# Two-layer diffusion transformer: gated recurrences, windowed attention with sinks, convolutional FFN

A Trainium2 kernel in Tile, and a series of changes to it. Each change is traced through the code, then its result is given.

For each of two layers `mixers` projects the normed input, runs the recurrent branches and windowed attention, `project_out` adds the result to `xl` and, in layer 0, `xc`, and `ffn` follows. The projection and FFN matmuls run as three products of hi and lo halves on TensorE into PSUM rings `a` (2 tiles) and `b` (4 tiles), with ScalarE and VectorE evacuating and SBUF tiles drawn from rings such as `h4`, `h2`, `wr` and `wd`. The adaLN modulation `mod` is computed by `ada_gen` generators, all but the first kept in `adas`; `ada_load` brings one block of `ada_w` and `ada_mm` multiplies it, in between the projections, attention steps and `up` calls. Semaphores and slots are handed out by the scheduler, and `InOrder` adds ordering edges between instructions of one engine.

## The inputs

The reference program's inputs, by name, type and shape:

~~~text
x: float32 [1, 1024, 1024]
c: float32 [1, 1024]
ctx: float32 [1, 256, 1024]
c_ctx: float32 [1024]
ada_w: float32 [2, 1024, 6144]
ada_b: float32 [2, 6144]
norm_mix_g: float32 [2, 1024]
norm_ffn_g: float32 [2, 1024]
w_in: float32 [2, 1024, 2560]
hg_lb_raw: float32 [2, 256]
hg_norm_g: float32 [2, 256]
att_sink: float32 [2, 8]
lru_conv_w: float32 [2, 4, 256]
lru_conv_b: float32 [2, 256]
lru_w_r: float32 [2, 2, 4, 64, 64]
lru_b_r: float32 [2, 2, 256]
lru_w_i: float32 [2, 2, 4, 64, 64]
lru_b_i: float32 [2, 2, 256]
lru_lambda: float32 [2, 2, 256]
w_out: float32 [2, 1024, 1024]
ffn_w_up: float32 [2, 1024, 5632]
ffn_conv_w: float32 [2, 3, 5632]
ffn_conv_b: float32 [2, 5632]
ffn_w_down: float32 [2, 2816, 1024]
final_norm_g: float32 [1024]
~~~

## The kernel

This version passes the check below. Parts that the changes do not touch are left out, as marked.

~~~python
from contextlib import ExitStack
import numpy as np
import concourse.bass as bass
import concourse.tile as tile
from concourse import mybir
from concourse._compat import with_exitstack
F32 = mybir.dt.float32
F32R = mybir.dt.float32r
BF16 = mybir.dt.bfloat16
U8 = mybir.dt.uint8
AF = mybir.ActivationFunctionType
ALU = mybir.AluOpType
PSUM = bass.MemoryType.PSUM
DRAM = bass.MemoryType.DRAM
P = 128
D = 1024
KT = 8
T = 1024
C = 256
TT = T + C
DEPTH = 2
EPS = 1e-6
DFF = 2816
NF = DFF // P
INW = 2816
O_Q, O_FF, O_FB, O_I, O_G = 0, 256, 512, 768, 1024
O_AQ, O_AK, O_AV, O_LX, O_LY = 1280, 1792, 1920, 2048, 2304
N4, N2, N1 = 33, 8, 25
def _consts():
# ... lines 30 to 39 left out
    diag = np.tile(s[:, None] == t[None, :], (1, 2)).astype(np.float32)
# ... lines 41 to 45 left out
    lv = np.tile(lv, (1, 1, 2)).astype(np.float32)
    inv = (np.float32(10000.0) ** (-np.arange(16, dtype=np.float32) / np.float32(16))).astype(np.float32)
    r = np.repeat(np.arange(T // 64, dtype=np.float32), 64)
    col = np.tile(np.arange(64, dtype=np.float32), T // 64)
    ang = np.concatenate([r[:, None] * inv, col[:, None] * inv], 1).astype(np.float32)
    ang = np.tile(ang, (1, 4)).T.astype(np.float64)
    cs = np.stack([np.cos(ang), np.sin(ang)], 1).astype(np.float32)
    return {"cf": cf, "lv": lv, "cs": np.ascontiguousarray(cs)}
PE_ENGINE = mybir.EngineType.PE
ACT_ENGINE = mybir.EngineType.Activation
POOL_ENGINE = mybir.EngineType.Pool
SP_ENGINE = mybir.EngineType.SP
LN_EXP = "natural_log_exp_and_others"
class InOrder:
    def __init__(self, tc, engine):
        self.tc, self.engine, self.last = tc, engine, None
    def __enter__(self):
        self.n0 = len(self.tc.nc.cur_bb.bb.instructions)
    def __exit__(self, *a):
        dep = mybir.DependencyInfo(mybir.DependencyClass.NoSync, mybir.DependencyReason.DATA)
        for i in self.tc.nc.cur_bb.bb.instructions[self.n0:]:
            if i.engine == self.engine:
                if self.last is not None:
                    self.tc.add_manual_dep(i, self.last, dep, reason="order")
                self.last = i.name
@with_exitstack
def tile_dit(ctx: ExitStack, tc: tile.TileContext, x, c, ctxt, c_ctx, ada_w, ada_b, norm_mix_g, norm_ffn_g,
# ... lines 73 to 76 left out
    V, S, G, PE = nc.vector, nc.scalar, nc.gpsimd, nc.tensor
    mult, add, sub = ALU.mult, ALU.add, ALU.subtract
    const = ctx.enter_context(tc.tile_pool(name="const", bufs=1))
    gp = ctx.enter_context(tc.tile_pool(name="gp", bufs=1))
    pp = ctx.enter_context(tc.tile_pool(name="pp", bufs=2, space=PSUM))
    dp = ctx.enter_context(tc.tile_pool(name="dp", bufs=1, space=DRAM))
    def ps(name):
        return pp.tile([P, 1024], F32, tag="a", name=name, bufs=2)
    def pb1(name):
        return pp.tile([P, 512], F32, tag="b", name=name, bufs=4)
    def L(name, dt=F32):
        return gp.tile([P, 1024], dt, tag="h4", name=name, bufs=N4)
    def H2(name, dt=F32):
        return gp.tile([P, 512], dt, tag="h2", name=name, bufs=N2)
    def X(name, dt=F32):
        return gp.tile([P, C], dt, tag="h1", name=name, bufs=N1)
    def wtile(tag, name, dt, bufs=2):
        return gp.tile([P, 1024], dt, tag=tag, name=name, bufs=bufs)
    def tiny(name, shape, bufs):
        return gp.tile(shape, F32, tag=name, name=name, bufs=bufs)
    def tap(name, ap):
        if dbg is not None and name in dbg:
            G.dma_start(out=dbg[name], in_=ap)
    cft = const.tile([P, 896], F32, name="cft")
# ... lines 101 to 104 left out
    def pack(items, dma=None):
# ... lines 106 to 113 left out
        ct = const.tile([P, n], F32, name="col_" + items[0][0])
# ... lines 115 to 119 left out
    def rv(a, s_):
        return a.rearrange(s_, p=P)
    late = InOrder(tc, SP_ENGINE)
    rts = []
    def load_x(t_):
        r = len(rts)
        rts.append(t_)
        with late:
            nc.sync.dma_start(out=t_, in_=x[0, r * P:(r + 1) * P, :] if r < 8 else ctxt[0, (r - 8) * P:(r - 7) * P, :])
# ... lines 129 to 131 left out
    def first():
        return sact if boot[0] else ExitStack()
    pack([("c", rv(c, "b (k p) -> (b k) p")), ("cc", rv(c_ctx, "(k p) -> k p")),
          ("ada_b", rv(ada_b, "l (k p) -> (l k) p")), ("nm", rv(norm_mix_g, "l (k p) -> (l k) p"))], S.dma_start)
    cl = const.tile([P, KT, 32], F32, name="cl")
# ... lines 137 to 141 left out
    mod = [const.tile([P, 48, 2], F32, name=f"mod{l}") for l in range(DEPTH)]
    def ada_gen(l, t, al, order=None):
        pt = pb1("ada")
        def load(i):
            wr = al()
            c0 = t * 2048 + i % 2 * 1024
            with order or ExitStack():
                nc.sync.dma_start(out=wr, in_=ada_w[l, i // 2 * P:(i // 2 + 1) * P, c0:c0 + 1024])
            return wr
        for i in range(2 * KT):
            k = i // 2
            wr = load(i)
            yield
            for j in range(2):
                q = 2 * (i % 2) + j
                PE.matmul(out=pt[32 * q:32 * q + 32, 0:512], lhsT=cl[:, k, :], rhs=wr[:, j * 512:(j + 1) * 512],
                          start=(k == 0), stop=(k == KT - 1), tile_position=(0, 32 * q))
            if i < 2 * KT - 1:
                yield
        ev = H2("adaev")
        with first():
            S.copy(out=ev, in_=pt[:, 0:512])
        pt = pb1("adat")
        for q4 in range(4):
            PE.transpose(out=pt[:, q4 * P:(q4 + 1) * P], in_=ev[:, q4 * P:(q4 + 1) * P], identity=ident)
        src = pt.rearrange("p (q j r) -> p j q r", q=4, j=4)[:, :, :, 0:2]
        b = rows["ada_b"][:, l * 48 + t * 16:l * 48 + t * 16 + 16]
        m_ = mod[l][:, t * 16:(t + 1) * 16, :].rearrange("p (j q) s -> p j q s", j=4)
        V.tensor_tensor(out=m_, in0=src,
                        in1=b.rearrange("p (j q) -> p j q", j=4).unsqueeze(3).to_broadcast([P, 4, 4, 2]), op=add)
        yield "end"
    acol = {}
    def ada_fin(l, which):
        g = rows["nm"] if which == 0 else rows["nf"]
        a = const.tile([P, 2, KT], F32, name=f"acol{l}{which}")
        b0 = 8 + 24 * which
        for s_ in range(2):
            V.scalar_tensor_tensor(out=a[:, s_, :], in0=mod[l][:, b0:b0 + 8, s_], scalar=1.0,
                                   in1=g[:, l * 8:l * 8 + 8], op0=add, op1=mult)
        acol[l, which] = a
    epsc = const.tile([P, 1], F32, name="epsc")
    G.memset(epsc, EPS)
    def rsqrt(o, tmp, v, order):
        with order:
            S.preload_act_table_set(LN_EXP)
            S.activation(out=o, in_=v, func=AF.Ln, bias=epsc)
            S.activation(out=o, in_=o, func=AF.Exp, scale=-0.5)
        S.activation(out=tmp, in_=o, func=AF.Square)
        V.scalar_tensor_tensor(out=tmp, in0=v, scalar=EPS, in1=tmp, op0=add, op1=mult)
        V.tensor_scalar(out=tmp, in0=tmp, scalar1=-0.5, scalar2=1.5, op0=mult, op1=add)
        V.tensor_tensor(out=o, in0=o, in1=tmp, op=mult)
    def rms(ms, n, order=None):
        s_, o, t = (ms[:, i, 0:n] for i in range(3))
        with order or InOrder(tc, ACT_ENGINE):
            if order is None:
                S.preload_act_table_set(LN_EXP)
            S.activation(out=o, in_=s_, func=AF.Ln, scale=1.0 / D, bias=epsc)
            S.activation(out=o, in_=o, func=AF.Exp, scale=-0.5)
        V.tensor_scalar(out=s_, in0=s_, scalar1=1.0 / D, scalar2=EPS, op0=mult, op1=add)
        V.tensor_tensor(out=t, in0=o, in1=o, op=mult)
        V.tensor_tensor(out=t, in0=t, in1=s_, op=mult)
        V.tensor_scalar(out=t, in0=t, scalar1=-0.5, scalar2=1.5, op0=mult, op1=add)
        V.tensor_tensor(out=o, in0=o, in1=t, op=mult)
# ... lines 205 to 218 left out
    def norm_block(xs, hi, lo, sl, l, which, s_):
        w = sl.stop - sl.start
        rs = []
        def step(k):
            A_ = acol[l, which][:, s_, k:k + 1]
            B_ = mod[l][:, 24 * which + k, s_:s_ + 1]
            hm = H2("hm")[:, 0:w]
            V.scalar_tensor_tensor(out=hm, in0=xs[k][:, sl], scalar=A_, in1=rs[0], op0=mult, op1=mult)
            S.activation(out=hi[k][:, sl], in_=hm, func=AF.Identity, bias=B_)
            V.scalar_tensor_tensor(out=lo[k][:, sl], in0=hm, scalar=B_, in1=hi[k][:, sl].bitcast(F32), op0=add, op1=sub)
        return [lambda: rs.append(rstd_of([a[:, sl] for a in xs], w))] + [lambda k=k: step(k) for k in range(KT)]
    def run(steps, n=1000):
        while n > 0 and steps:
            steps.pop(0)()
            n -= 1
    B0, B1, BC = slice(0, 512), slice(512, 1024), slice(0, C)
    def new_h(mk, pre):
        return [mk(f"{pre}h{k}", F32R) for k in range(KT)], [mk(f"{pre}l{k}", F32R) for k in range(KT)]
    def split(hi, lo, raw, eng=V):
        with first():
            S.copy(out=hi, in_=raw)
        eng.tensor_tensor(out=lo, in0=raw, in1=hi.bitcast(F32), op=sub)
    def k8(t_):
        return t_.rearrange("p (k f) -> p k f", k=KT)
    def load_w(*srcs, ring="wr"):
        raw = wtile(ring, "wr", F32, 1)
        for ks, psl, fs, a in srcs:
            nc.sync.dma_start(out=k8(raw)[psl, ks, fs], in_=a)
        hi = wtile("wh", "wh", F32R)
        lo = wtile("wl", "wl", F32R)
        split(hi, lo, raw)
        return [k8(hi)[:, k, :] for k in range(KT)], [k8(lo)[:, k, :] for k in range(KT)]
    ALL = slice(None)
    def w_cols(w2, c0, n=P):
        return w2[:, c0:c0 + n].rearrange("(k p) f -> p k f", p=P)
    def mm3(o, wh, wl, hh, hl):
        nk = len(wh)
        for k in range(nk):
            for pi in range(3):
                PE.matmul(out=o, lhsT=wl[k] if pi == 2 else wh[k], rhs=hl[k] if pi == 1 else hh[k],
                          start=(k == 0 and pi == 0), stop=(k == nk - 1 and pi == 2))
    def cut(h, sl):
        return [a[:, sl] for a in h[0]], [a[:, sl] for a in h[1]]
    xpark = [dp.tile([P, KT, T], F32, name=f"xpark{i}") for i in range(DEPTH)]
    cpark = dp.tile([P, KT, C], F32, name="cpark")
    adas = []
    loaded = [False]
    def ada_load():
        if adas and not loaded[0]:
            next(adas[0])
            loaded[0] = True
    def ada_mm():
        if loaded[0]:
            loaded[0] = False
            if next(adas[0], "end") == "end":
                adas.pop(0)
    def ada_step():
        ada_mm()
        ada_load()
    onec = const.tile([P, P], F32, name="onec")
    G.memset(onec, 1.0)
    xl = [L(f"x{k}") for k in range(KT)]
    xc = [X(f"xc{k}") for k in range(KT)]
    jk = ps("jk")
    rss = []
    def take_x(r0, n, dst, sl):
        ms = tiny("xst", [P, 3, 4], 3)
        for r in range(n):
            with sact:
                S.activation(out=jk, in_=rts[r0 + r], func=AF.Square, accum_out=ms[:, 0, r:r + 1])
        rms(ms, n, sact)
        dg = H2("dg")[:, 0:n * P]
        for r in range(n):
            V.tensor_scalar(out=dg[:, r * P:(r + 1) * P], in0=ident, scalar1=ms[:, 1, r:r + 1], scalar2=None, op0=mult)
        for k in range(KT):
            pt = pb1("xt")
            for r in range(n):
                PE.transpose(out=pt[:, r * P:(r + 1) * P], in_=rts[r0 + r][:, k * P:(k + 1) * P], identity=ident)
            with sact:
                (S.copy if k % 2 else V.tensor_copy)(out=dst[k][:, sl], in_=pt[:, 0:n * P])
        pr_ = pb1("rsb")[:, 0:n * P]
        PE.matmul(out=pr_, lhsT=onec, rhs=dg, start=True, stop=True)
        rs = H2("rsb")[:, 0:n * P]
        with sact:
            S.copy(out=rs, in_=pr_)
        rss.append(rs)
    def first_h(*a):
        with sdve if a[1] is None else ExitStack():
            first_h_(*a)
    def first_h_(h, xs, sl, off, rs, s_):
        for k in range(KT):
# ... lines 310 to 316 left out
            A_, B_ = acol[0, 0][:, s_, k:k + 1], mod[0][:, k, s_:s_ + 1]
            hm = H2("hm")[:, 0:sl.stop - sl.start]
            V.scalar_tensor_tensor(out=hm, in0=xs[k][:, sl], scalar=A_, in1=rs[:, sl.start - off:sl.stop - off], op0=mult, op1=mult)
            with sact:
                S.activation(out=h[0][k][:, sl], in_=hm, func=AF.Identity, bias=B_)
            V.scalar_tensor_tensor(out=h[1][k][:, sl], in0=hm, scalar=B_, in1=h[0][k][:, sl].bitcast(F32), op0=add, op1=sub)
    for _ in range(4):
        load_x(L("ld"))
    first_ada = ada_gen(0, 0, lambda: L("aw"), late)
    take_x(0, 4, xl, B0)
    xn = [[X(f"n{k}") for k in range(KT)] for _ in range(2)]
    take_x(4, 4, xl, B1)
    for i in range(2):
        for k in range(KT):
            b = slice(i * C, (i + 1) * C)
            V.tensor_tensor(out=xn[i][k], in0=xl[k][:, b], in1=rss[0][:, b], op=mult)
    for i, _ in enumerate(first_ada):
        if i == 24:
            load_x(L("ld"))
            load_x(L("ld"))
            take_x(8, 2, xc, BC)
    ada_fin(0, 0)
    def load_iv(W, order):
        o_ = []
        for k0 in range(0, KT, 2):
            r_ = wtile(("wr", "wd", "wh", "wl")[k0 // 2], "ivr", F32, (1, 1, 2, 2)[k0 // 2])
            hl_ = (L("ivh", F32R), L("ivl", F32R)) if k0 else (wtile("wh", "ivh", F32R), wtile("wl", "ivl", F32R))
            raw, hi, lo = (f_[:, 0:768].rearrange("p (k f) -> p k f", k=2) for f_ in (r_, *hl_))
            rows_ = W[k0 * P:(k0 + 2) * P]
            with order:
                nc.sync.dma_start(out=raw[:, :, 0:256], in_=rows_[:, O_I:O_I + 256].rearrange("(k p) f -> p k f", p=P))
                nc.sync.dma_start(out=raw[:, :, 256:384], in_=rows_[:, O_AV:O_AV + P].rearrange("(k p) f -> p k f", p=P))
            split(hi, lo, raw, G if boot[0] and k0 % 4 else V)
            o_ += [(hi[:, i, :], lo[:, i, :]) for i in range(2)]
        return o_, raw
    wiv0, last_raw = load_iv(w_in[0], late)
# ... lines 353 to 357 left out
    def ada_tile():
        aring[1] += 1
        return wtile(aring[0][aring[1] % len(aring[0])], "aw", F32, 1)
# ... lines 361 to 367 left out
    def start_h(i):
        if i < 2:
            first_h(hl, xl, slice(512 + i * 256, 768 + i * 256), 512, rss[1], 0)
        else:
            first_h(hc, xc, BC, 0, rss[2], 1)
    def start_rest():
        with late:
            nc.sync.dma_start(out=cft[:, P:896], in_=cf[:, P:896])
        lvt = const.tile([P, 6, P], U8, name="lvt")
        lvf = wtile("wd", "lvf", F32, 1)[:, 0:768].rearrange("p (a b) -> p a b", a=6)
        sink = const.tile([P, DEPTH, 8], F32, name="sink")
# ... lines 379 to 381 left out
        bft = const.tile([P, 3, P], BF16, name="bft")
# ... lines 383 to 386 left out
        nsink = const.tile([P, DEPTH, 8], F32, name="nsink")
# ... lines 388 to 400 left out
        lbt = const.tile([P, 6, 2], F32, name="lbt")
# ... lines 402 to 411 left out
        lam = const.tile([P, 5, 8], F32, name="lam")
# ... lines 413 to 424 left out
    UN = ((0, C), (C, 512), (C + 512, 512))
    KVN = ({c_: c_ + 1 for c_ in range(9)}, {1: 0, 0: 9, **{c_: c_ - 1 for c_ in range(3, 10)}})
    def hsl(hd):
        return slice(64 * hd, 64 * hd + 64)
    def vw(t_, off, dims):
        return bass.AP(t_.tensor, t_.offset + off, [list(t_.ap[0])] + [list(d) for d in dims])
    def sel(t_, m, w, q0, n):
        return vw(t_, q0, [(2 * m, n // (2 * m)), (w + m, 2), (1, m)])
    def mixers(l, hl, hc, steps):
        want = l < DEPTH - 1
        W = w_in[l]
        pre = []
        def proj(srcs, lat=True, cx=True):
            wh, wl = pre.pop() if pre else load_w(*srcs)
            pl = pc = None
            if lat:
                pl = ps("pl")
                for b in (B0, B1):
                    mm3(pl[:, b], wh, wl, *cut(hl, b))
                    ada_step()
            if cx:
                pc = pb1("pc")[:, 0:C]
                mm3(pc, wh, wl, *cut(hc, BC))
            return pl, pc
        def pr(c0, **kw):
            return proj([(ALL, ALL, ALL, w_cols(W, c0))], **kw)
        wiv = wiv0 if l == 0 else load_iv(W, ExitStack())[0]
        it = [H2("itc"), L("it1"), L("it2")]
        it = [a.rearrange("p (c f) -> p c f", f=256) for a in it]
        vtl, vtc = L("vt").rearrange("p (c f) -> p c f", f=P), X("vtc").rearrange("p (c f) -> p c f", f=P)
        def vt(ch):
            return vtc[:, ch, :] if ch < 2 else vtl[:, ch - 2, :]
        for ch in list(range(2, 10)) + [0, 1]:
            hh, t0 = (hc, ch * P) if ch < 2 else (hl, (ch - 2) * P)
            po = pb1("iv")
            for k in range(KT):
                for pi in range(3):
                    PE.matmul(out=po[:, 0:384], lhsT=hh[1 if pi == 1 else 0][k][:, t0:t0 + P],
                              rhs=wiv[k][1 if pi == 2 else 0], start=(k == 0 and pi == 0), stop=(k == 7 and pi == 2))
            with first():
# ... lines 465 to 475 left out
        def hg_in(p):
            fk = L("FKc").rearrange("p (a t) -> p a t", a=4)
            F2 = [fk[:, 0:2, :]] + [L("F2").rearrange("p (d t) -> p d t", d=2) for _ in range(2)]
            K2 = [fk[:, 2:4, :]] + [L("K2").rearrange("p (d t) -> p d t", d=2) for _ in range(2)]
            def srcs_of(pl, pc):
                return [pc, pl[:, B0], pl[:, B1]]
            for d, o_ in ((0, O_FF), (1, O_FB)):
# ... lines 483 to 510 left out
            def ST(d, ch):
                return STc[:, d, ch, :] if ch < 2 else STl[:, d, ch - 2, :]
# ... lines 513 to 604 left out
            def dec(d, ch):
                g = 0 if ch < 2 else 1 + (ch - 2) // 4
                ci = ch - UN[g][0] // P
                return Tc[g][:, d, ci:ci + 1]
# ... lines 609 to 624 left out
        ypl = dp.tile([P, 4, T], F32, name=f"ypl{l}")
        ypc = dp.tile([P, 4, C], F32, name=f"ypc{l}")
# ... lines 627 to 658 left out
        def act(**kw):
            with order:
                S.activation(**kw)
        for p in range(2):
            pl, pc = pr(O_LX + p * P)
            def cw(j):
                i = (l * 4 + j) * 2 + p
                return rows["lcw"][:, i:i + 1]
# ... lines 667 to 676 left out
            R_, I_, H_, A_ = {}, {}, {}, {}
# ... lines 678 to 719 left out
        qsp = dp.tile([P, 10, 8, P], F32, name=f"qsp{l}")
# ... lines 721 to 723 left out
        def roped(pl, b):
            a = H2("ra")
            S.copy(out=a, in_=pl)
            pr_ = pb1("rot")
            PE.matmul(out=pr_, lhsT=rot, rhs=a, start=True, stop=True)
            t2, r = H2("rb"), H2("rc")
            V.tensor_tensor(out=t2, in0=pr_, in1=snt[:, b], op=mult)
            G.tensor_tensor(out=r, in0=a, in1=cst[:, b], op=mult)
            V.tensor_tensor(out=r, in0=r, in1=t2, op=add)
            return r
        KH, KL = [[None] * 2 for _ in range(2)], [[None] * 2 for _ in range(2)]
        kc = L("kc", F32R).rearrange("p (a t) -> p a t", a=4)
        for kv in range(2):
            KH[kv], KL[kv] = [kc[:, kv, :], L("kh", F32R)], [kc[:, 2 + kv, :], L("kl", F32R)]
        def keys(pl, pc):
            for si, b, r in ((0, BC, pc), (1, B0, None), (1, B1, None)):
                if si:
                    r = roped(pl[:, b], b)
                for kv in range(2):
                    kh, kl, s_, o_ = KH[kv][si][:, b], KL[kv][si][:, b], hsl(kv), hsl(1 - kv)
                    S.copy(out=kh[s_], in_=r[s_])
                    V.tensor_tensor(out=kl[s_], in0=r[s_], in1=kh[s_].bitcast(F32), op=sub)
                    S.copy(out=kh[o_], in_=kh[s_].bitcast(F32))
                    S.copy(out=kl[o_], in_=kl[s_].bitcast(F32))
        def queries(j, p0, p1, pc):
            for q0, b, mk, r in ((0, BC, X, pc), (2, B0, H2, p0), (6, B1, H2, p1)):
                if r is None:
                    continue
                if q0:
                    r = roped(r, b)
                hi, lo = mk("qh", F32R), mk("ql", F32R)
                S.mul(out=hi, in_=r, mul=-0.125)
                V.scalar_tensor_tensor(out=lo, in0=r, scalar=-0.125, in1=hi.bitcast(F32), op0=mult, op1=sub)
                for hd in range(2):
                    for half, src in ((0, hi), (1, lo)):
                        nc.sync.dma_start(out=qsp[hsl(half), q0:q0 + (4 if q0 else 2), 2 * j + hd, :],
                                          in_=src.bitcast(F32)[hsl(hd)].rearrange("p (b t) -> p b t", t=P))
        def q_proj(j):
            pl, pc = pr(O_AQ + j * P, cx=want)
            return pl[:, B0], pl[:, B1], pc
        def q_parts(j, outs):
            wh, wl = load_w((ALL, ALL, ALL, w_cols(W, O_AQ + j * P)))
            for hh, b in ((hl, B0), (hl, B1)) + (((hc, BC),) if want else ()):
                o = pb1("q")[:, 0:b.stop - b.start]
                outs.append(o)
                hi, lo = cut(hh, b)
                for k in range(KT):
                    for pi in range(3):
                        PE.matmul(out=o, lhsT=wl[k] if pi == 2 else wh[k], rhs=lo[k] if pi == 1 else hi[k],
                                  start=(k == 0 and pi == 0), stop=(k == KT - 1 and pi == 2))
                    if k % 2:
                        yield
        ya = {}
        def att_keys(qb):
            return [] if qb < 2 else list(range(max(2, qb - 1), min(10, qb + 2)))
        order, porder = InOrder(tc, PE_ENGINE), InOrder(tc, POOL_ENGINE)
        grp = [(2, 0), (3, 0), (2, 1), (3, 1)]
        for qb in (0, 4, 5, 1, 6, 7, 8, 9) if want else range(4, 10):
            grp += [(qb, 0), (qb, 1)]
        qts, sts, pbs, ptss, yr = {}, {}, {}, {}, {}
        def att_scores(qb, kv, hh):
            if hh == 0:
                sts[qb, kv] = tiny("st", [P, 4, 4], 6)
            qt, st = qts[qb, kv], sts[qb, kv]
            kl_ = att_keys(qb)
            nloc = len(kl_) * P
            s0 = 512 - nloc
            h = 4 * kv + hh
            sc = ps("sc")
            parts = [(sc[:, 512:768], 0, BC)]
            if nloc:
                parts.append((sc[:, s0:512], 1, slice((kl_[0] - 2) * P, (kl_[0] - 2) * P + nloc)))
            with order:
                for o_, si, ksl in parts:
                    ms = []
                    if si and qb > 2:
                        ms.append((0, s0))
                    if si and qb < 9:
                        ms.append((1, 384))
                    for pi, k_ in enumerate((KH[kv][si], KL[kv][si])):
                        PE.matmul(out=o_, lhsT=qt[:, hh, :], rhs=k_[:, ksl], start=(pi == 0), stop=(pi == 1 and not ms))
                    for mi, (w_, m0) in enumerate(ms):
                        PE.matmul(out=sc[:, m0:m0 + P], lhsT=identb, rhs=bft[:, 1 + w_, :], start=False,
                                  stop=(mi == len(ms) - 1))
            c_ = slice(hh, hh + 1)
            V.tensor_reduce(out=st[:, 0, c_], in_=sc[:, s0:768], axis=mybir.AxisListType.X, op=ALU.min)
            with porder:
                G.tensor_scalar(out=st[:, 1, c_], in0=st[:, 0, c_], scalar1=nsink[:, l, h:h + 1], scalar2=None, op0=ALU.min)
            ring = (None, "wl", "wh", None)[hh] if grp.index((qb, kv)) > 3 else None
            pb = (wtile(ring, "pb", F32) if ring else L("pb"))[:, 0:nloc + C]
            S.activation(out=pb, in_=sc[:, s0:768], func=AF.Exp, bias=st[:, 1, c_], scale=-1.0,
                         accum_out=st[:, 2, c_])
            pbs.setdefault((qb, kv), []).append(pb)
            if hh == 3:
                V.tensor_tensor(out=st[:, 3, :], in0=st[:, 1, :], in1=sink[:, l, 4 * kv:4 * kv + 4], op=add)
                S.activation(out=st[:, 3, :], in_=st[:, 3, :], func=AF.Exp)
                V.tensor_tensor(out=st[:, 2, :], in0=st[:, 2, :], in1=st[:, 3, :], op=add)
                V.reciprocal(out=st[:, 2, :], in_=st[:, 2, :])
                for h_ in range(4):
                    pb = pbs[qb, kv][h_]
                    V.tensor_scalar(out=pb, in0=pb, scalar1=st[:, 2, h_:h_ + 1], scalar2=None, op0=mult)
        def att_transpose(qb, kv, j):
            nk = len(att_keys(qb)) + 2
            if kv == 0 and j == 0:
                ptss[qb] = {}
            for i in range(j * nk // 4, (j + 1) * nk // 4):
                if kv == 0:
                    ptss[qb][i] = L("pts").rearrange("p (v t) -> p v t", v=2)
                pt = pb1("pt")
                with order:
                    for hh in range(4):
                        PE.transpose(out=pt[:, hh * P:(hh + 1) * P], in_=pbs[qb, kv][hh][:, i * P:(i + 1) * P], identity=ident)
                if i in (1, 3):
                    V.tensor_copy(out=ptss[qb][i][:, kv, :], in_=pt)
                else:
                    S.copy(out=ptss[qb][i][:, kv, :], in_=pt)
        povs = {}
        def att_pv(qb, j):
            kbs = att_keys(qb) + [0, 1]
            nk = len(kbs)
            if j == 0:
                povs[qb] = pb1("pov")
            pov = povs[qb]
            for iv in range(j * 2 * nk // 8, (j + 1) * 2 * nk // 8):
                i, v_ = divmod(iv, 2)
                with order:
                    PE.matmul(out=pov[hsl(v_), :], lhsT=vt(kbs[i])[:, hsl(v_)], rhs=ptss[qb][i][:, v_, :], start=(i == 0),
                              stop=(i == nk - 1))
            if j == 7:
                if qb // 2 not in yr:
                    yr[qb // 2] = L("yar")
                S.copy(out=yr[qb // 2][:, (qb % 2) * 512:(qb % 2 + 1) * 512], in_=pov)
        LT, LP = 6, 11
        pvs, done = [], set()
        def att_load(g_):
            if g_ < len(grp):
                qb, kv = grp[g_]
                qt = H2("qt", F32R).rearrange("p (h t) -> p h t", t=P)
                with porder:
                    G.dma_start(out=qt, in_=qsp[:, qb, 4 * kv:4 * kv + 4])
                qts[qb, kv] = qt
        def att_step(s_):
            if s_ == 0:
                att_load(0)
                att_load(1)
            elif s_ % 4 == 0:
                att_load(s_ // 4 + 1)
            if s_ < 4 * len(grp):
                att_scores(*grp[s_ // 4], s_ % 4)
            g_, j = divmod(s_ - LT, 4)
            if 0 <= g_ < len(grp):
                att_transpose(*grp[g_], j)
                if j == 3:
                    qb, kv = grp[g_]
                    if (qb, 1 - kv) in done:
                        pvs.extend((s_ + 2, qb, j_) for j_ in range(8))
                    done.add((qb, kv))
            if pvs and pvs[0][0] <= s_:
                att_pv(*pvs.pop(0)[1:])
            if l == 0 and s_ % 2 and s_ < 4 * len(grp) - 40:
                ada_step()
        outs = []
        with order:
            k_ = pr(O_AK)
            q0_ = q_proj(0)
            keys(*k_)
            q1_ = q_proj(1)
            queries(0, *q0_)
            q2_ = q_proj(2)
            queries(1, *q1_)
            parts = q_parts(3, outs)
            for _ in range(4):
                next(parts)
            queries(2, *q2_)
        n_, left = 0, True
        while left:
            if n_ % 2 == 0 and n_ < 8:
                att_step(n_ // 2)
            with order:
                left = next(parts, 0) is None
            n_ += 1
        for i_ in range((n_ + 1) // 2, 4):
            att_step(i_)
        with order:
            queries(3, *(outs + [None])[0:3])
        aring[0] = ["wd", "wr"]
        s_ = 4
        while s_ < 4 * len(grp) + LT or pvs:
            att_step(s_)
            s_ += 1
        ada_mm()
        aring[0] = ["wd"]
        if l == 0:
            ada_fin(0, 1)
        for i_, a in yr.items():
            hi, lo = L("yah", F32R), L("yal", F32R)
            split(hi, lo, a)
            ya[i_] = [t_.rearrange("p (b j t) -> p b j t", b=2, j=4) for t_ in (hi, lo)]
        yl, yc = {}, {}
        for i, k in enumerate((0, 1, 6, 7)):
            for mk, yp, dst in ((L, ypl, yl),) + (((X, ypc, yc),) if want else ()):
                t_, hi, lo = mk("yb"), mk("yh", F32R), mk("ylo", F32R)
                G.dma_start(out=t_, in_=yp[:, i, :])
                split(hi, lo, t_)
                dst[k] = (hi, lo)
        return yl, yc, ya
    def project_out(l, y, xl, xc):
        yl, yc, ya = y
        W = w_out[l]
        def one(m, wh, wl, o, t0, w):
            for ci, c0 in enumerate(range(0, w, 256)):
                for ki, k in enumerate((2, 3, 4, 5)):
                    for pi in range(3):
                        a = ya[(t0 + c0) // 256][1 if pi == 1 else 0][:, :, k - 2, :]
                        PE.matmul(out=o[:, c0:c0 + 256].rearrange("p (b t) -> p b t", b=2), lhsT=wl[k] if pi == 2 else wh[k],
                                  rhs=a, start=(ci == 0 and ki == 0 and pi == 0), stop=False, skip_group_check=True)
            for ki, k in enumerate((0, 1, 6, 7)):
                a = yc[k] if t0 < C else yl[k]
# ... lines 942 to 945 left out
        for part in range(2):
            for m in range(KT):
# ... lines 948 to 958 left out
                if part == 1 and xc is not None:
                    po = pb1("yoc")[:, 0:C]
                    one(m, wh, wl, po, 0, C)
                    V.scalar_tensor_tensor(out=xc[m], in0=po, scalar=mod[l][:, 16 + m, 1:2], in1=xc[m], op0=mult, op1=add)
                yield part, m
    def ffn(l, h, xs, hc_, xc, last=False):
        WU, WD = ffn_w_up[l], ffn_w_down[l]
        u_, acts, wd = {}, {}, {}
        jobs = [(0, h, T)] + ([(1, hc_, C)] if hc_ is not None else [])
        def up_w(f, val):
            return load_w((ALL, ALL, ALL, w_cols(WU, (f + NF * val) * P)))
        pre = {(0, v): up_w(0, v) for v in range(2)}
        yield "ready"
        def up(f, val):
            col = f + NF * val
            wh, wl = pre.pop((f, val)) if (f, val) in pre else up_w(f, val)
            def cw(j):
                return rows[f"fcw{l}{j}"][:, col:col + 1]
            ada_load()
            for s_, hh, n in jobs:
                pu = pb1("puc")[:, 0:C] if s_ else ps("pu")
                for b in ((BC,) if s_ else (B0, B1)):
                    mm3(pu[:, b], wh, wl, *cut(hh, b))
                if s_:
                    uu = u_.pop((1, f), None) if val else None
                    if uu is None:
                        uu = H2("uc")
                        u_[1, f] = uu
                    u = uu[:, val * C:(val + 1) * C]
                else:
                    u = L("u")
                    if not val:
                        u_[0, f] = u
                S.activation(out=u, in_=pu, func=AF.Identity, scale=cw(1), bias=rows[f"fcb{l}"][:, col:col + 1])
                V.scalar_tensor_tensor(out=u[:, 1:n], in0=pu[:, 0:n - 1], scalar=cw(0), in1=u[:, 1:n], op0=mult, op1=add)
                V.scalar_tensor_tensor(out=u[:, 0:n - 1], in0=pu[:, 1:n], scalar=cw(2), in1=u[:, 0:n - 1], op0=mult, op1=add)
                if not val:
                    with sact if last and f == NF - 1 else ExitStack():
                        S.activation(out=u, in_=u, func=AF.Silu)
                        if last and f == NF - 1:
                            S.preload_act_table_set(LN_EXP)
                else:
                    g = uu[:, 0:C] if s_ else u_.pop((0, f))
                    V.tensor_tensor(out=u, in0=g, in1=u, op=mult)
                    if s_:
                        a2 = H2("ac", F32R)
                        ah, al = a2[:, 0:C], a2[:, C:2 * C]
                    else:
                        ah, al = L("ah", F32R), L("al", F32R)
                    split(ah, al, u)
                    acts[s_, f] = (ah, al)
            ada_mm()
        def load_down(f):
            raw = wtile("wd", "dr", F32, 1)
            nc.sync.dma_start(out=raw, in_=WD[f * P:(f + 1) * P, :])
            dh, dl = L("dh", F32R), L("dl", F32R)
            split(dh, dl, raw)
            wd[f] = (dh, dl)
        def down(fs, s_, b):
            w = b.stop - b.start
            x_ = xc if s_ else xs
            for m in range(KT):
                c_ = slice(m * P, (m + 1) * P)
                po = pb1("pd")[:, 0:w]
                mm3(po, [wd[f][0][:, c_] for f in fs], [wd[f][1][:, c_] for f in fs],
                    [acts[s_, f][0][:, b] for f in fs], [acts[s_, f][1][:, b] for f in fs])
                V.scalar_tensor_tensor(out=x_[m][:, b], in0=po, scalar=mod[l][:, 40 + m, s_:s_ + 1], in1=x_[m][:, b],
                                       op0=mult, op1=add)
                yield m
        dj = [(0, B0), (0, B1)] + ([(1, BC)] if hc_ is not None else [])
        up(0, 0)
# ... lines 1030 to 1046 left out
    def norm_final(r):
        pt = ps("fo")
        for k in range(KT):
            PE.transpose(out=pt[:, k * P:(k + 1) * P], in_=xl[k][:, r * P:(r + 1) * P], identity=ident)
        ot = L("ot")
        ms = tiny("xst", [P, 3, 4], 3)
        with sact:
            S.activation(out=ot, in_=pt, func=AF.Square, accum_out=ms[:, 0, 0:1])
        rms(ms, 1, sact)
        V.scalar_tensor_tensor(out=ot, in0=pt, scalar=ms[:, 1, 0:1], in1=fing, op0=mult, op1=mult)
        nc.sync.dma_start(out=out[0, r * P:(r + 1) * P, :], in_=ot)
    steps = {}
    for l in range(DEPTH):
        want = l < DEPTH - 1
        y = mixers(l, hl, hc, steps)
        xl = [L(f"x{k}") for k in range(KT)]
        xc = [X(f"xc{k}") for k in range(KT)] if want else None
        for k in range(KT):
            G.dma_start(out=xl[k], in_=xpark[l][:, k, :])
        if want:
            for k in range(KT):
                G.dma_start(out=xc[k], in_=cpark[:, k, :])
        h2 = new_h(L, "h")
        h2c = new_h(X, "c") if want else None
        steps0 = norm_block(xl, *h2, B0, l, 1, 0)
        for part, m in project_out(l, y, xl, xc):
            if part:
                run(steps0, 1)
        f_ = ffn(l, h2, xl, h2c, xc, not want)
        next(f_)
        run(steps0)
        run(norm_block(xl, *h2, B1, l, 1, 0))
        if want:
            run(norm_block(xc, *h2c, BC, l, 1, 1))
            for ji, m in f_:
                if ji == 0 and m == 0:
                    for w_ in range(2):
                        ada_fin(1, w_)
# ... lines 1085 to 1105 left out
_INS = ['x', 'c', 'ctx', 'c_ctx', 'ada_w', 'ada_b', 'norm_mix_g', 'norm_ffn_g', 'w_in', 'hg_lb_raw', 'hg_norm_g',
        'att_sink', 'lru_conv_w', 'lru_conv_b', 'lru_w_r', 'lru_b_r', 'lru_w_i', 'lru_b_i', 'lru_lambda', 'w_out',
        'ffn_w_up', 'ffn_conv_w', 'ffn_conv_b', 'ffn_w_down', 'final_norm_g']
_OUTS = [((1, 1024, 1024), 'float32')]
def kernel(**inputs):
# ... lines 1111 to 1117 left out
    for name in _INS:
        a = _np.ascontiguousarray(inputs[name])
        arrays[f"in_{name}_dram"] = a
        args.append(nc.dram_tensor(f"in_{name}_dram", a.shape, _mybir.dt.from_np(a.dtype), kind="ExternalInput").ap())
    for name, a in _consts().items():
        arrays[f"const_{name}_dram"] = a
        args.append(nc.dram_tensor(f"const_{name}_dram", a.shape, _mybir.dt.from_np(a.dtype), kind="ExternalInput").ap())
    for i, (shape, dtype) in enumerate(_OUTS):
        dt = _mybir.dt.from_np(_np.dtype(dtype))
        args.append(nc.dram_tensor(f"out_{i}_dram", shape, dt, kind="ExternalOutput").ap())
# ... lines 1128 to 1133 left out
~~~

## The check

Each version is built for the chip and then run in the instruction-level simulator with its race detector on. The run must end, and the outputs must be finite and agree with the reference within bounds. A version can fail by a data race (a PSUM bank conflict among them), a semaphore race, a deadlock, NaN or inf, wrong values, a read of memory that it has not written, or a refusal by the build. The simulator fills memory that was never written with NaN and refuses most reads of bytes that still belong to an earlier tile. Tile gives a tile its slot at its first write; tiles of one tag take their slots in the order in which the code first writes them, while other ready work may be reordered; a deadlock over slots is found when the kernel is built.

## Change 1, to the kernel above

This one passes the check and is taken as given; a later change starts from it.

~~~diff
--- before.py
+++ after.py
@@ -746,12 +746,13 @@
                     S.copy(out=kh[o_], in_=kh[s_].bitcast(F32))
                     S.copy(out=kl[o_], in_=kl[s_].bitcast(F32))
         def queries(j, p0, p1, pc):
-            for q0, b, mk, r in ((0, BC, X, pc), (2, B0, H2, p0), (6, B1, H2, p1)):
+            for q0, b, mk, r in ((0, BC, H2, pc), (2, B0, L, p0), (6, B1, L, p1)):
                 if r is None:
                     continue
                 if q0:
                     r = roped(r, b)
-                hi, lo = mk("qh", F32R), mk("ql", F32R)
+                hl_ = mk("qh", F32R).rearrange("p (a t) -> p a t", a=2)
+                hi, lo = hl_[:, 0, :], hl_[:, 1, :]
                 S.mul(out=hi, in_=r, mul=-0.125)
                 V.scalar_tensor_tensor(out=lo, in0=r, scalar=-0.125, in1=hi.bitcast(F32), op0=mult, op1=sub)
                 for hd in range(2):
@@ -833,7 +834,7 @@
                 with order:
                     for hh in range(4):
                         PE.transpose(out=pt[:, hh * P:(hh + 1) * P], in_=pbs[qb, kv][hh][:, i * P:(i + 1) * P], identity=ident)
-                if i in (1, 3):
+                if i == 3:
                     V.tensor_copy(out=ptss[qb][i][:, kv, :], in_=pt)
                 else:
                     S.copy(out=ptss[qb][i][:, kv, :], in_=pt)
@@ -892,7 +893,7 @@
             q2_ = q_proj(2)
             queries(1, *q1_)
             parts = q_parts(3, outs)
-            for _ in range(4):
+            for _ in range(6):
                 next(parts)
             queries(2, *q2_)
         n_, left = 0, True
@@ -902,10 +903,16 @@
             with order:
                 left = next(parts, 0) is None
             n_ += 1
-        for i_ in range((n_ + 1) // 2, 4):
+        n_ = min(4, (n_ + 1) // 2)
+        for i_ in range(n_, 4):
+            if i_ == n_ + 1:
+                with order:
+                    queries(3, *(outs + [None])[0:3])
+                outs = None
             att_step(i_)
-        with order:
-            queries(3, *(outs + [None])[0:3])
+        if outs:
+            with order:
+                queries(3, *(outs + [None])[0:3])
         aring[0] = ["wd", "wr"]
         s_ = 4
         while s_ < 4 * len(grp) + LT or pvs:
@@ -923,7 +930,7 @@
         for i, k in enumerate((0, 1, 6, 7)):
             for mk, yp, dst in ((L, ypl, yl),) + (((X, ypc, yc),) if want else ()):
                 t_, hi, lo = mk("yb"), mk("yh", F32R), mk("ylo", F32R)
-                G.dma_start(out=t_, in_=yp[:, i, :])
+                nc.sync.dma_start(out=t_, in_=yp[:, i, :])
                 split(hi, lo, t_)
                 dst[k] = (hi, lo)
         return yl, yc, ya
@@ -1062,10 +1069,12 @@
         xl = [L(f"x{k}") for k in range(KT)]
         xc = [X(f"xc{k}") for k in range(KT)] if want else None
         for k in range(KT):
-            G.dma_start(out=xl[k], in_=xpark[l][:, k, :])
+            with porder:
+                G.dma_start(out=xl[k], in_=xpark[l][:, k, :])
         if want:
             for k in range(KT):
-                G.dma_start(out=xc[k], in_=cpark[:, k, :])
+                with porder:
+                    G.dma_start(out=xc[k], in_=cpark[:, k, :])
         h2 = new_h(L, "h")
         h2c = new_h(X, "c") if want else None
         steps0 = norm_block(xl, *h2, B0, l, 1, 0)
~~~

## Change 2, on top of change 1

~~~diff
--- before.py
+++ after.py
@@ -777,14 +777,14 @@
         ya = {}
         def att_keys(qb):
             return [] if qb < 2 else list(range(max(2, qb - 1), min(10, qb + 2)))
-        order, porder = InOrder(tc, PE_ENGINE), InOrder(tc, POOL_ENGINE)
+        order = InOrder(tc, PE_ENGINE)
         grp = [(2, 0), (3, 0), (2, 1), (3, 1)]
         for qb in (0, 4, 5, 1, 6, 7, 8, 9) if want else range(4, 10):
             grp += [(qb, 0), (qb, 1)]
         qts, sts, pbs, ptss, yr = {}, {}, {}, {}, {}
         def att_scores(qb, kv, hh):
             if hh == 0:
-                sts[qb, kv] = tiny("st", [P, 4, 4], 6)
+                sts[qb, kv] = tiny("st", [P, 2, 4], 6)
             qt, st = qts[qb, kv], sts[qb, kv]
             kl_ = att_keys(qb)
             nloc = len(kl_) * P
@@ -807,22 +807,15 @@
                         PE.matmul(out=sc[:, m0:m0 + P], lhsT=identb, rhs=bft[:, 1 + w_, :], start=False,
                                   stop=(mi == len(ms) - 1))
             c_ = slice(hh, hh + 1)
-            V.tensor_reduce(out=st[:, 0, c_], in_=sc[:, s0:768], axis=mybir.AxisListType.X, op=ALU.min)
-            with porder:
-                G.tensor_scalar(out=st[:, 1, c_], in0=st[:, 0, c_], scalar1=nsink[:, l, h:h + 1], scalar2=None, op0=ALU.min)
+            S.copy(out=sc[:, 768:769], in_=nsink[:, l, h:h + 1])
+            V.tensor_reduce(out=st[:, 0, c_], in_=sc[:, s0:769], axis=mybir.AxisListType.X, op=ALU.min)
             ring = (None, "wl", "wh", None)[hh] if grp.index((qb, kv)) > 3 else None
-            pb = (wtile(ring, "pb", F32) if ring else L("pb"))[:, 0:nloc + C]
-            S.activation(out=pb, in_=sc[:, s0:768], func=AF.Exp, bias=st[:, 1, c_], scale=-1.0,
-                         accum_out=st[:, 2, c_])
+            pb = (wtile(ring, "pb", F32) if ring else L("pb"))[:, 0:nloc + C + 1]
+            S.activation(out=pb, in_=sc[:, s0:769], func=AF.Exp, bias=st[:, 0, c_], scale=-1.0,
+                         accum_out=st[:, 1, c_])
             pbs.setdefault((qb, kv), []).append(pb)
-            if hh == 3:
-                V.tensor_tensor(out=st[:, 3, :], in0=st[:, 1, :], in1=sink[:, l, 4 * kv:4 * kv + 4], op=add)
-                S.activation(out=st[:, 3, :], in_=st[:, 3, :], func=AF.Exp)
-                V.tensor_tensor(out=st[:, 2, :], in0=st[:, 2, :], in1=st[:, 3, :], op=add)
-                V.reciprocal(out=st[:, 2, :], in_=st[:, 2, :])
-                for h_ in range(4):
-                    pb = pbs[qb, kv][h_]
-                    V.tensor_scalar(out=pb, in0=pb, scalar1=st[:, 2, h_:h_ + 1], scalar2=None, op0=mult)
+            V.reciprocal(out=st[:, 1, c_], in_=st[:, 1, c_])
+            V.tensor_scalar(out=pb[:, 0:nloc + C], in0=pb[:, 0:nloc + C], scalar1=st[:, 1, c_], scalar2=None, op0=mult)
         def att_transpose(qb, kv, j):
             nk = len(att_keys(qb)) + 2
             if kv == 0 and j == 0:
@@ -918,7 +911,6 @@
         while s_ < 4 * len(grp) + LT or pvs:
             att_step(s_)
             s_ += 1
-        ada_mm()
         aring[0] = ["wd"]
         if l == 0:
             ada_fin(0, 1)
@@ -930,7 +922,7 @@
         for i, k in enumerate((0, 1, 6, 7)):
             for mk, yp, dst in ((L, ypl, yl),) + (((X, ypc, yc),) if want else ()):
                 t_, hi, lo = mk("yb"), mk("yh", F32R), mk("ylo", F32R)
-                nc.sync.dma_start(out=t_, in_=yp[:, i, :])
+                G.dma_start(out=t_, in_=yp[:, i, :])
                 split(hi, lo, t_)
                 dst[k] = (hi, lo)
         return yl, yc, ya
~~~

The change folds the sink into column 768 of `sc`, normalises each head separately, drops the local `porder` and the `ada_mm()` after attention, and returns the `yb` loads to `G`. Two things are to be checked: whether `st[:, 1, c_]` is the full softmax denominator, sink included, and whether an ada load left pending in `loaded` is consumed without blocking the `wd` or `wr` ring.

`queries` multiplies by -0.125, so `sc` holds negated scores, the sign of `nsink`. Matmuls fill columns `s0` to 767, and `S.copy` then writes column 768 in the same bank, which the scheduler serialises. `tensor_reduce` over `sc[:, s0:769]` yields minus the maximum, sink included. `Exp` with that bias sums nloc + 257 terms into `st[:, 1, c_]`, the last being the sink's. The reciprocal is therefore of the full denominator, and the nloc + C columns that `att_transpose` reads are scaled by it.

`att_load` now uses the `porder` that already wraps the `xl` loads. Sixteen `proj` calls give 32 ada steps and odd `s_` below 40 give 20, so block 52 = 3 × 16 + 4 stays pending, the fourth of its generator. Its `pt` has held a `b` slot since block 0.

In the first `up`, `ada_load()` returns because `loaded[0]` is set, and `ada_mm()` issues the two matmuls. They need only `cl`, `aw` and `pt`, and lie outside `order`, so they can run ahead of any weight load waiting on `wd` or `wr` and free that slot.

Verdict: it passes the check.

Result: the version passed the check.

## Change 3, on top of change 2

~~~diff
--- before.py
+++ after.py
@@ -911,6 +911,7 @@
         while s_ < 4 * len(grp) + LT or pvs:
             att_step(s_)
             s_ += 1
+        ada_mm()
         aring[0] = ["wd"]
         if l == 0:
             ada_fin(0, 1)
@@ -922,7 +923,7 @@
         for i, k in enumerate((0, 1, 6, 7)):
             for mk, yp, dst in ((L, ypl, yl),) + (((X, ypc, yc),) if want else ()):
                 t_, hi, lo = mk("yb"), mk("yh", F32R), mk("ylo", F32R)
-                G.dma_start(out=t_, in_=yp[:, i, :])
+                nc.sync.dma_start(out=t_, in_=yp[:, i, :])
                 split(hi, lo, t_)
                 dst[k] = (hi, lo)
         return yl, yc, ya
@@ -1006,7 +1007,6 @@
                         ah, al = L("ah", F32R), L("al", F32R)
                     split(ah, al, u)
                     acts[s_, f] = (ah, al)
-            ada_mm()
         def load_down(f):
             raw = wtile("wd", "dr", F32, 1)
             nc.sync.dma_start(out=raw, in_=WD[f * P:(f + 1) * P, :])
@@ -1061,12 +1061,10 @@
         xl = [L(f"x{k}") for k in range(KT)]
         xc = [X(f"xc{k}") for k in range(KT)] if want else None
         for k in range(KT):
-            with porder:
-                G.dma_start(out=xl[k], in_=xpark[l][:, k, :])
+            G.dma_start(out=xl[k], in_=xpark[l][:, k, :])
         if want:
             for k in range(KT):
-                with porder:
-                    G.dma_start(out=xc[k], in_=cpark[:, k, :])
+                G.dma_start(out=xc[k], in_=cpark[:, k, :])
         h2 = new_h(L, "h")
         h2c = new_h(X, "c") if want else None
         steps0 = norm_block(xl, *h2, B0, l, 1, 0)
~~~

The change moves the `ada_mm()` call from the end of `up` to the end of attention, issues the `yb` loads from `nc.sync`, and takes the `xl`/`xc` loads out of `porder`. Two things are to be checked: whether the `xl` and `xc` loads get their slots without a cycle when unchained, and whether the generators in `adas` write all of `mod[1]` before `ada_fin(1, w_)` reads it.

The `xl` and `xc` loads are the first writes of eight `h4` and eight `h1` tiles, in code order with or without a chain. Taking them out of `porder` removes edges on the Pool engine and adds none that the old chain did not imply, so no circle over slots can come from it.

Each generator spends 16 blocks on 16 of the 48 columns of `mod[l]`. After `first_ada` five remain, 80 blocks: two for `mod[0]`, three for `mod[1]`. Their matmuls are issued only by `ada_mm()`. In layer 0, 16 `proj` calls with two `ada_step()` each and the 20 odd `s_` below 40 give 52 steps, and the call after attention closes block 52. Even all 22 column blocks of `INW` would give only 44 + 20 = 64.

In `up` only `ada_load()` is left. The first call loads a block and sets `loaded[0]`; the other 43 return at its test. Of `mod[1]` just the first third is written, after 48 blocks, and four blocks of the second are accumulated. `ada_fin(1, 1)` then reads `mod[1]` columns 32 to 39, which nothing has written.

Verdict: it reads memory that it has not written, or goes out of bounds.

Result: the version read memory that it had not written, or went out of bounds.

~~~text
RuntimeError: Attempt to read data for sbuf tensor mod1_91 (id: 15) accessed memory that's uninitialized
~~~

## Change 4, to the kernel above

~~~diff
--- before.py
+++ after.py
@@ -806,22 +806,15 @@
                         PE.matmul(out=sc[:, m0:m0 + P], lhsT=identb, rhs=bft[:, 1 + w_, :], start=False,
                                   stop=(mi == len(ms) - 1))
             c_ = slice(hh, hh + 1)
-            V.tensor_reduce(out=st[:, 0, c_], in_=sc[:, s0:768], axis=mybir.AxisListType.X, op=ALU.min)
-            with porder:
-                G.tensor_scalar(out=st[:, 1, c_], in0=st[:, 0, c_], scalar1=nsink[:, l, h:h + 1], scalar2=None, op0=ALU.min)
+            S.copy(out=sc[:, 768:769], in_=nsink[:, l, h:h + 1])
+            V.tensor_reduce(out=st[:, 0, c_], in_=sc[:, s0:769], axis=mybir.AxisListType.X, op=ALU.min)
             ring = (None, "wl", "wh", None)[hh] if grp.index((qb, kv)) > 3 else None
-            pb = (wtile(ring, "pb", F32) if ring else L("pb"))[:, 0:nloc + C]
-            S.activation(out=pb, in_=sc[:, s0:768], func=AF.Exp, bias=st[:, 1, c_], scale=-1.0,
-                         accum_out=st[:, 2, c_])
+            pb = (wtile(ring, "pb", F32) if ring else L("pb"))[:, 0:nloc + C + 1]
+            S.activation(out=pb, in_=sc[:, s0:769], func=AF.Exp, bias=st[:, 0, c_], scale=-1.0,
+                         accum_out=st[:, 1, c_])
             pbs.setdefault((qb, kv), []).append(pb)
-            if hh == 3:
-                V.tensor_tensor(out=st[:, 3, :], in0=st[:, 1, :], in1=sink[:, l, 4 * kv:4 * kv + 4], op=add)
-                S.activation(out=st[:, 3, :], in_=st[:, 3, :], func=AF.Exp)
-                V.tensor_tensor(out=st[:, 2, :], in0=st[:, 2, :], in1=st[:, 3, :], op=add)
-                V.reciprocal(out=st[:, 2, :], in_=st[:, 2, :])
-                for h_ in range(4):
-                    pb = pbs[qb, kv][h_]
-                    V.tensor_scalar(out=pb, in0=pb, scalar1=st[:, 2, h_:h_ + 1], scalar2=None, op0=mult)
+            V.reciprocal(out=st[:, 1, c_], in_=st[:, 1, c_])
+            V.tensor_scalar(out=pb[:, 0:nloc + C], in0=pb[:, 0:nloc + C], scalar1=st[:, 1, c_], scalar2=None, op0=mult)
         def att_transpose(qb, kv, j):
             nk = len(att_keys(qb)) + 2
             if kv == 0 and j == 0:
~~~

The change writes the negated sink into column 768 of `sc`, so that the minimum and the `Exp` sum cover it, and normalises each head's `pb` at once. Two things are to be checked: whether `sc[:, 768:769]` holds the sink value when `tensor_reduce` and `Exp` read it, and whether the `qt` loads, now alone in `porder`, get their `h2` slots without a cycle.

`sc` is 1024 fp32 columns over two banks; column 768 shares the second with the context scores in 512 to 767. The matmuls write `s0` to 767 and stand before `S.copy`, and the scheduler serialises the two engines on that bank, then puts `tensor_reduce` and `Exp` behind the copy. No matmul names column 768, and the Trainium skill's page "PSUM — Partial Sum Buffer" states that a group's first matmul clears written-bits, not data. So both readers get the sink, `accum_out` sums nloc + 257 terms, at most 641 of the 1024 columns of `pb`, and the reciprocal covers the sink too.

Each `qt` is first written by `att_load`, in code order in `h2`, and freed by the score matmuls of its four heads. The chain used to run load, `G.tensor_scalar`, load; now load follows load, an order it already implied. The first writes of `qt`, `sc`, `st` and `pb` keep their order. The copy needs only `sc` and `nsink`, and a head's scaling nothing of later heads. So no cycle arises.

Verdict: it passes the check.

Result: the version passed the check.
